# A change to a kernel

A Trainium2 kernel in Tile. Each change is traced through the code before it is run; then its result is given, and at the end why.

## The inputs

From the reference program:

~~~python
D_MODEL = 2048
BATCH = 1
SEQ = 256
DEPTH = 2
N_MIXERS = 2
N_ATTN = (DEPTH + 1) // 2
N_HGRN = DEPTH // 2
ATTN_HEAD_DIM = 64
ATTN_HEADS = D_MODEL // ATTN_HEAD_DIM
ATTN_KV_HEADS = ATTN_HEADS // 8
ATTN_GROUP = ATTN_HEADS // ATTN_KV_HEADS
WINDOW = 128
BLOCK = 128
ATTN_Q_DIM = ATTN_HEADS * ATTN_HEAD_DIM
ATTN_KV_DIM = ATTN_KV_HEADS * ATTN_HEAD_DIM
ATTN_IN_DIM = ATTN_Q_DIM + 2 * ATTN_KV_DIM
ATTN_SCALE = 1.0 / math.sqrt(ATTN_HEAD_DIM)
HGRN_EXPAND = 128
HGRN_HEADS = D_MODEL // HGRN_EXPAND
HGRN_DK = HGRN_EXPAND
HGRN_DV = D_MODEL // HGRN_HEADS
HGRN_FDIM = HGRN_HEADS * HGRN_DK
HGRN_IDIM = HGRN_HEADS * HGRN_DV
HGRN_IN_DIM = 2 * HGRN_FDIM + 2 * HGRN_IDIM
HGRN_SCALE = 1.0 / math.sqrt(HGRN_DK)
CHUNK = 64
D_FF = 4 * D_MODEL
N_MOD = 6
EPS = 1e-6
kernel_name = "hybrid_swa_hgrn2_block"
_first_inputs = setup_inputs
_narrow_inputs = setup_inputs
~~~

The reference program's inputs, by name, type and shape:

~~~text
x: float32 [1, 256, 2048]
c: float32 [1, 2048]
mod_w: float32 [2, 2048, 12288]
mod_b: float32 [2, 12288]
norm_mix: float32 [2, 2048]
norm_mlp: float32 [2, 2048]
attn_w_in: float32 [1, 2048, 2560]
attn_w_out: float32 [1, 2048, 2048]
attn_q_gain: float32 [1, 64]
attn_k_gain: float32 [1, 64]
attn_sinks: float32 [1, 32]
hgrn_w_in: float32 [1, 2048, 8192]
hgrn_w_out: float32 [1, 2048, 2048]
hgrn_o_gain: float32 [1, 16, 128]
hgrn_lb_logits: float32 [2, 2048]
mlp_w1: float32 [2, 2048, 8192]
mlp_w2: float32 [2, 8192, 2048]
~~~

## The kernel

This version passes the check below. Parts that the changes do not touch are left out, as marked.

~~~python
from contextlib import ExitStack
import concourse.bass as bass
import concourse.tile as tile
from concourse import mybir
from concourse._compat import with_exitstack
F32 = mybir.dt.float32
F32R = mybir.dt.float32r
I32 = mybir.dt.int32
AF = mybir.ActivationFunctionType
ALU = mybir.AluOpType
AX = mybir.AxisListType
P = 128
T = 256
D = 2048
KB = 16
F = 8192
NCHUNK = F // D
EPS = 1e-6
HEADS = 32
HD = 64
NQ = 16
HG = 16
NRAW = 5
LAG = 2
GA = 12
DT = 3
DV = 1
UN = 3
NB = 4
NW = 5
NCST = 553
class Queue:
    def __init__(self, tc, engine, last, pin):
        self.tc, self.engine, self.last, self.pin = tc, engine, last, pin
    def __getattr__(self, name):
        fn = getattr(self.engine, name)
        def call(*args, **kw):
            r = fn(*args, **kw)
            if self.pin and self.last:
                self.tc.add_manual_dep(
                    r.ins, self.last[-1],
                    mybir.DependencyInfo(mybir.DependencyClass.NoSync, mybir.DependencyReason.DATA),
                    reason="issue order")
            self.last[:] = [r.ins.name]
            return r
        return call
@with_exitstack
def trunk(ctx, tc, a, out):
    nc = tc.nc
    dve, act, sp, pool_q = nc.vector, nc.scalar, nc.sync, nc.gpsimd
    last = []
    pe, pep = Queue(tc, nc.tensor, last, False), Queue(tc, nc.tensor, last, True)
    const = ctx.enter_context(tc.tile_pool(name="const", bufs=1))
    wpool = ctx.enter_context(tc.tile_pool(name="wpool", bufs=NW))
    xpool = ctx.enter_context(tc.tile_pool(name="xpool", bufs=1))
    tmp = ctx.enter_context(tc.tile_pool(name="tmp", bufs=2))
    psum = ctx.enter_context(tc.tile_pool(name="psum", bufs=1, space=bass.MemoryType.PSUM))
    cst = const.tile([P, NCST], F32, tag="cst", name="cst")
    sp.dma_start(out=cst, in_=a["cst"])
    cond = const.tile([P, D], F32, tag="cond", name="cond")
    xt = [xpool.tile([P, 4, T], F32, tag=f"x{k}", name=f"x{k}") for k in range(4)]
    X = [xt[k // 4][:, k % 4, :] for k in range(KB)]
    col = iter(range(0, NCST))
    def part(n):
        c = next(col)
        for _ in range(n - 1):
            next(col)
        return cst[:, c:c + n]
# ... lines 69 to 76 left out
    ones = const.tile([P, P], F32, tag="ones", name="ones")
    dve.memset(ones, 1.0)
    epsc = const.tile([P, 1], F32, tag="epsc", name="epsc")
    dve.memset(epsc, EPS)
    mods = const.tile([P, 2, 96], F32, tag="mods", name="mods")
    cth = const.tile([P, KB], F32, tag="cth", name="cth")
# ... lines 83 to 85 left out
    for i in range(4):
        cd = tmp.tile([P, 4, P], F32, tag="w", name="cd", bufs=3)
        for j in range(4):
            dve.tensor_scalar(out=cd[:, j, :], in0=ident, scalar1=ccol[:, 4 * i + j:4 * i + j + 1],
                              scalar2=None, op0=ALU.mult)
        cb = psum.tile([P, 2 * T], F32, tag="mm", name="cb", bufs=3)
        pe.matmul(cb, lhsT=ones, rhs=cd, start=True, stop=True)
        act.copy(out=cond[:, i * 2 * T:(i + 1) * 2 * T], in_=cb)
    lb = const.tile([P, HG], F32, tag="lb", name="lb")
    om = const.tile([P, HG], F32, tag="om", name="om")
# ... lines 96 to 107 left out
    def rsqrt(v, y, t, b):
        dve.tensor_scalar(out=y.bitcast(I32), in0=v.bitcast(I32), scalar1=-0.5,
                          scalar2=float(0x5F3759DF), op0=ALU.mult, op1=ALU.add)
        dve.tensor_scalar(out=b, in0=v, scalar1=-0.5, scalar2=None, op0=ALU.mult)
        for _ in range(3):
            dve.tensor_tensor(out=t, in0=y, in1=y, op=ALU.mult)
            dve.tensor_tensor(out=t, in0=t, in1=b, op=ALU.mult)
            dve.scalar_tensor_tensor(out=y, in0=t, scalar=1.5, in1=y, op0=ALU.add, op1=ALU.mult)
    seq = []
    wpos = []
    def put(items, mod_items=(), per=None):
        mod_items = list(mod_items)
        n = len(items)
        done = 0
        for i, it in enumerate(items):
            want = -(-len(mod_items) * (i + 1) // n) if per is None else min(len(mod_items), per(i))
            while done < want:
                seq.append(mod_items[done])
                done += 1
            wpos.append(len(seq))
            seq.append(("w", len(wpos) - 1, it))
        seq.extend(mod_items[done:])
    def mods_of(l, which, k0=0, n=KB):
        return [("m", l, which * 16 + j) for j in range(k0, k0 + n)]
    def two(l, w1, w2, k0, n):
        return [e for p in zip(mods_of(l, w1, k0, n), mods_of(l, w2, k0, n)) for e in p]
    def gsets(sets_, base):
        return [("g", l, w * 16 + k, q, a["mod_g"][base + s, q])
                for s, (l, w, k) in enumerate(sets_) for q in range(4)]
    SH1, SC1, G1, SH2, SC2, G2 = range(6)
    KH = KB // 2
    seq += two(0, SC1, SH1, 0, KH)
    put([a["ain"][0, i] for i in range(10)], two(0, SC1, SH1, KH, KH), per=lambda i: (3 * i) // 2)
    put([a["ain"][1, i] for i in range(10)],
        gsets([(0, G1, 4 * s) for s in range(4)], 0), per=lambda i: 4 * ((i + 1) // 2) if i < 9 else 16)
    put([a["aout"][n] for n in range(16)],
        gsets([(0, w, k) for k in (0, 4) for w in (SC2, SH2)], 4) + two(0, SC2, SH2, KH, KH),
        per=lambda i: GA if i < 2 else GA + (i - 1) * (32 - GA) // 14)
    put([a["m1h"][0, i] for i in range(8)])
    put([a["m1h"][1, i] for i in range(8)])
    rest = []
    for c in range(NCHUNK):
        if c > 0:
            rest += [a["mlp1a"][(c - 1) * 16 + n] for n in range(16)]
        rest += [a["mlp2"][0, n * NCHUNK + c] for n in range(16)]
    put(rest, mods_of(0, G2) + two(1, SC1, SH1, 0, KB) + mods_of(1, G1))
    put([a["hin"][i] for i in range(64)], two(1, SC2, SH2, 0, KB))
    put([a["hout"][n] for n in range(16)])
    rest = []
    for c in range(NCHUNK):
        rest += [a["mlp1b"][c * 16 + n] for n in range(16)]
        rest += [a["mlp2"][1, n * NCHUNK + c] for n in range(16)]
    put(rest, mods_of(1, G2), per=lambda i: i // 4 + 1)
    raws = {}
    st = {"load": 0, "prep": 0, "w": 0}
    W = {}
    ready = set()
    def load_to(p):
        while st["load"] <= p and st["load"] < len(seq):
            e = seq[st["load"]]
            r = wpool.tile([P, D], F32, tag="raw", name="raw", bufs=NRAW)
            sp.dma_start(out=r, in_=a["mod_w"][e[1], e[2]] if e[0] == "m" else e[-1])
            raws[st["load"]] = r
            st["load"] += 1
    load_to(1)
    for k in range(4):
        sp.dma_start(out=xt[k], in_=a["x"][k])
    def prep_one():
        p = st["prep"]
        load_to(p)
        e = seq[p]
        r = raws.pop(p)
        if e[0] == "m":
            dve.tensor_tensor_reduce(out=r, in0=r, in1=cond, scale=1.0, scalar=0.0,
                                     op0=ALU.mult, op1=ALU.add,
                                     accum_out=mods[:, e[1], e[2]:e[2] + 1])
        elif e[0] == "g":
            gemv(*e[1:4], r)
        else:
            W[e[1]] = []
            for i in range(2):
                part = r[:, i * (D // 2):(i + 1) * (D // 2)]
                wh = wpool.tile([P, D // 2], F32R, tag="wh", name="wh")
                wl = wpool.tile([P, D // 2], F32R, tag="wl", name="wl")
                act.copy(out=wh, in_=part)
                dve.tensor_tensor(out=wl, in0=part, in1=wh.bitcast(F32), op=ALU.subtract)
                W[e[1]].append((wh, wl))
        st["prep"] += 1
        if e[0] == "m":
            ready.add(e[1:])
        load_to(p + NRAW)
    def gemv(l, col, q, r):
        if q == 0:
            st["gv"] = mmtile()
        gv = st["gv"]
        for k in range(4):
            pe.matmul(gv[32 * k:32 * k + 32, :], lhsT=cst[:, 4 * q + k:4 * q + k + 32],
                      rhs=r[:, k * 2 * T:(k + 1) * 2 * T], start=(q == 0), stop=(q == 3))
        if q == 3:
            row = wt(2 * T)
            act.copy(out=row, in_=gv)
            def fin():
                tp = psum.tile([P, 4, P], F32, tag="sm", name="gt", bufs=1)
                for j in range(4):
                    pep.transpose(tp[:, j, :], row[:, j * P:(j + 1) * P], ident)
                dve.tensor_reduce(out=mods[:, l, col:col + 4],
                                  in_=tp.rearrange("p j (g c) -> p j g c", c=32)[:, :, :, 0],
                                  axis=AX.X, op=ALU.add)
                ready.update((l, col + j) for j in range(4))
            fin()
    def prep_mods(l, which, upto=KB):
        while any((l, which * 16 + k) not in ready for k in range(upto)):
            if any(e[0] == "m" and e[1:] == (l, which * 16 + k) or e[0] == "g" and e[1] == l
                   and 0 <= which * 16 + k - e[2] < 4
                   for k in range(upto) for e in seq[st["prep"]:]):
                prep_one()
            else:
                hook()
    class Feed:
        def __init__(self, l, half, rbs):
            self.a, self.k, self.H = (l, half, rbs), 0, []
        def poll(self, upto=KB):
            l, half, rbs = self.a
            while self.k < upto and all((l, w * 16 + self.k + j) in ready for j in range(2)
                                        for w in ((SH1, SC1) if half == 0 else (SH2, SC2))):
                mod_prep(l, half, self.k, 2)
                for j in range(2):
                    self.H.append(make_h(l, half, rbs, self.k + j, 0))
                self.k += 2
        def need(self, upto):
            while self.k < upto:
                l, half, _ = self.a
                sh, sc = (SH1, SC1) if half == 0 else (SH2, SC2)
                prep_mods(l, sh, self.k + 2)
                prep_mods(l, sc, self.k + 2)
                self.poll(upto)
    def ahead(extra):
        w = min(st["w"] + extra, len(wpos) - 1)
        while st["prep"] <= wpos[w]:
            prep_one()
    bg = []
    bgst = {"slot": 0, "n": 0}
    def later(delay, fn):
        bg.append((bgst["slot"] + delay, bgst["n"], fn))
        bgst["n"] += 1
        bg.sort(key=lambda e: (e[0], e[1]))
    def hook():
        bgst["slot"] += 1
        while bg and bg[0][0] <= bgst["slot"]:
            bg.pop(0)[2]()
    def flush():
        while bg:
            hook()
    def mmtile():
        return psum.tile([P, 2 * T], F32, tag="mm", name="mm", bufs=3)
    def wtile(key, kb):
        wh, wl = W[key][kb // KH]
        c = slice((kb % KH) * P, (kb % KH + 1) * P)
        return wh[:, c], wl[:, c]
    def mm_std(op, evac, count=1, fold=False):
        keys = list(range(st["w"], st["w"] + count))
        ahead(count - 1)
        pss = [mmtile() for _ in keys]
        for kb in range(KB):
            while op[kb] is None:
                hook()
            for i, key in enumerate(keys):
                wh, wl = wtile(key, kb)
                if fold:
                    three(pss[i][:, :T], wh, wl, op[kb], kb == 0, kb == KB - 1)
                else:
                    pe.matmul(pss[i], lhsT=wh, rhs=op[kb][:, :2 * T], start=(kb == 0), stop=False)
                    pe.matmul(pss[i][:, :T], lhsT=wl, rhs=op[kb][:, :T], start=False,
                              stop=(kb == KB - 1))
                if (kb * count + i) % 4 == 3:
                    hook()
        for i, key in enumerate(keys):
            evac(pss[i])
            W.pop(key)
        st["w"] += count
        ahead(LAG - 1)
    def three(ps, wh, wl, o, first, last):
        pe.matmul(ps, lhsT=wh, rhs=o[:, :T], start=first, stop=False)
        pe.matmul(ps, lhsT=wh, rhs=o[:, T:2 * T], start=False, stop=False)
        pe.matmul(ps, lhsT=wl, rhs=o[:, :T], start=False, stop=last)
    def mm_u(op, evac):
        key = st["w"]
        ahead(0)
        ps = mmtile()
        for kb in range(KB):
            wh, wl = wtile(key, kb)
            u = op[kb]
            pe.matmul(ps[:, :T + 2], lhsT=wh, rhs=u[:, :T + 2], start=(kb == 0), stop=False)
            pe.matmul(ps[:, :T], lhsT=wh, rhs=u[:, T + 2:], start=False, stop=False)
            pe.matmul(ps[:, :T + 2], lhsT=wl, rhs=u[:, :T + 2], start=False, stop=(kb == KB - 1))
            if kb % 4 == 3:
                hook()
        sc = tmp.tile([P, 1], F32, tag="swc", name="swc", bufs=4)
        dve.tensor_reduce(out=sc, in_=ps[:, T:T + 2], axis=AX.X, op=ALU.add)
        evac(ps[:, :T], sc)
        W.pop(key)
        st["w"] += 1
        ahead(LAG - 1)
    def mm_half(op, half, evac):
        key = st["w"]
        ahead(0)
        ps = mmtile()
        for u in range(2):
            wh, wl = W[key][u]
            for k in range(KH):
                three(ps[:, u * T:(u + 1) * T], wh[:, k * P:(k + 1) * P], wl[:, k * P:(k + 1) * P],
                      op[half * KH + k], k == 0, k == KH - 1)
                if k % 4 == 3:
                    hook()
        evac(ps)
        W.pop(key)
        st["w"] += 1
        ahead(LAG - 1)
    def mm_v(op, half, ps, first, last):
        key = st["w"]
        ahead(0)
        for k in range(KH):
            wh, wl = W[key][k // 4]
            c = slice((k % 4) * T, (k % 4 + 1) * T)
            o = op[half * KH + k]
            for b in range(2):
                f = first and k == 0 and b == 0
                hs = slice(b * P, (b + 1) * P)
                ls = slice(T + b * P, T + (b + 1) * P)
                d = ps[:, b * T:(b + 1) * T]
                pe.matmul(d, lhsT=o[:, hs], rhs=wh[:, c], start=f, stop=False)
                pe.matmul(d, lhsT=o[:, ls], rhs=wh[:, c], start=False, stop=False)
                pe.matmul(d, lhsT=o[:, hs], rhs=wl[:, c], start=False,
                          stop=(last and k == KH - 1 and b == 1))
            if k % 2 == 1:
                hook()
        W.pop(key)
        st["w"] += 1
    def wt(cols=T, name="w"):
        return tmp.tile([P, cols], F32, tag="w", name=name, bufs=3)
    def total(ps, out_t):
        t = wt()
        act.copy(out=t, in_=ps[:, T:])
        dve.tensor_tensor(out=out_t, in0=ps[:, :T], in1=t, op=ALU.add)
    def hilo(opt, src_t):
        act.copy(out=opt[:, :T], in_=src_t)
        dve.tensor_tensor(out=opt[:, T:2 * T], in0=src_t, in1=opt[:, :T].bitcast(F32), op=ALU.subtract)
    nstate = {}
    def norm_add(kb):
        sq = wt()
        act.activation(out=sq, in_=X[kb], func=AF.Square)
        if kb == 0:
            nstate["ss"] = psum.tile([P, T], F32, tag="pv", name="ss", bufs=1)
        g = slice((kb % 4) * 32, (kb % 4 + 1) * 32)
        pe.matmul(nstate["ss"][g, :], lhsT=ones[:, :32], rhs=sq, start=(kb < 4), stop=(kb >= 12))
        if kb == KB - 1:
            nstate["sc"] = wt()
            act.copy(out=nstate["sc"], in_=nstate["ss"])
    def norm_rstd():
        ss = psum.tile([P, 2], F32, tag="sm", name="sst", bufs=1)
        for b in range(2):
            pe.matmul(ss[:, b:b + 1], lhsT=nstate["sc"][:, b * P:(b + 1) * P], rhs=quad,
                      start=True, stop=True)
        sm = tmp.tile([P, 8], F32, tag="nsm", name="nsm")
        dve.tensor_scalar(out=sm[:, 0:2], in0=ss, scalar1=1.0 / D, scalar2=EPS,
                          op0=ALU.mult, op1=ALU.add)
        rsqrt(sm[:, 0:2], sm[:, 2:4], sm[:, 4:6], sm[:, 6:8])
        dg = tmp.tile([P, T], F32, tag="dg", name="dg", bufs=1)
        for b in range(2):
            dve.tensor_scalar(out=dg[:, b * P:(b + 1) * P], in0=ident, scalar1=sm[:, 2 + b:3 + b],
                              scalar2=None, op0=ALU.mult)
        nstate["dg"] = dg
    def norm_bcast():
        rb = psum.tile([P, T], F32, tag="sm", name="rb", bufs=1)
        pe.matmul(rb, lhsT=ones, rhs=nstate["dg"], start=True, stop=True)
        rbs = tmp.tile([P, T], F32, tag="rbs", name="rbs", bufs=1)
        act.copy(out=rbs, in_=rb)
        return rbs
    def norm_finish():
        norm_rstd()
        return norm_bcast()
    gsc = const.tile([P, 4, KB], F32, tag="gsc", name="gsc")
    def mod_bias(l, which, k0=0, n=KB):
        s = mods[:, l, which * 16 + k0: which * 16 + k0 + n]
        dve.tensor_tensor(out=s, in0=s, in1=modb[:, l, which * 16 + k0: which * 16 + k0 + n],
                          op=ALU.add)
    def mod_prep(l, half, k0=0, n=KB):
        sh, sc = (SH1, SC1) if half == 0 else (SH2, SC2)
        mod_bias(l, sh, k0, n)
        mod_bias(l, sc, k0, n)
        g = l * 2 + half
        dve.scalar_tensor_tensor(out=gsc[:, g, k0:k0 + n],
                                 in0=mods[:, l, sc * 16 + k0: sc * 16 + k0 + n], scalar=1.0,
                                 in1=gains[:, g, k0:k0 + n], op0=ALU.add, op1=ALU.mult)
    def make_h(l, half, rbs, kb, s):
        sh = SH1 if half == 0 else SH2
        g = l * 2 + half
        t = tmp.tile([P, T], F32, tag="ht", name="ht", bufs=2)
        dve.scalar_tensor_tensor(out=t, in0=X[kb], scalar=gsc[:, g, kb:kb + 1], in1=rbs,
                                 op0=ALU.mult, op1=ALU.mult)
        shc = mods[:, l, sh * 16 + kb: sh * 16 + kb + 1]
        h = optile(sets[s], kb)
        act.activation(out=h[:, :T], in_=t, func=AF.Identity, bias=shc)
        dve.scalar_tensor_tensor(out=h[:, T:2 * T], in0=t, scalar=shc, in1=h[:, :T].bitcast(F32),
                                 op0=ALU.add, op1=ALU.subtract)
        return h
    sets = ["h", "o"]
    def optile(s, kb, dt=F32R):
        return xpool.tile([P, 2 * T + 2], dt, tag=f"{s}{kb}", name=f"{s}{kb}")
    def make_u(l, half, kb):
        g = gsc[:, l * 2 + half, kb:kb + 1]
        u = optile(sets[0], kb)
        act.activation(out=u[:, :T], in_=X[kb], func=AF.Copy, scale=g)
        act.copy(out=u[:, T:T + 2], in_=ustate["sw"][:, kb, :].bitcast(F32))
        dve.scalar_tensor_tensor(out=u[:, T + 2:], in0=X[kb], scalar=g, in1=u[:, :T].bitcast(F32),
                                 op0=ALU.mult, op1=ALU.subtract)
        return u
    def start_u(l, half):
        sh = SH1 if half == 0 else SH2
        c = mods[:, l, sh * 16: sh * 16 + KB]
        sw = tmp.tile([P, KB, 2], F32R, tag="sw", name="swt", bufs=1)
        act.copy(out=sw[:, :, 0], in_=c)
        dve.tensor_tensor(out=sw[:, :, 1], in0=c, in1=sw[:, :, 0].bitcast(F32), op=ALU.subtract)
        ustate["sw"] = sw
        ustate["next"] = (l, half)
        ustate["U"] = [None] * KB
    def resid(l, which, n, ps):
        dve.scalar_tensor_tensor(out=X[n], in0=ps[:, :T], scalar=mods[:, l, which * 16 + n: which * 16 + n + 1],
                                 in1=X[n], op0=ALU.mult, op1=ALU.add)
    def evac_res(l, which, n):
        def f(ps):
            resid(l, which, n, ps)
            finish_x(n)
        return f
    ustate = {"U": None, "next": None}
    def finish_x(n):
        if ustate["next"] is not None:
            ustate["U"][n] = make_u(*ustate["next"], n)
        if n < KB - 1:
            later(2, lambda: norm_add(n))
        elif ustate["next"] is None:
            norm_add(n)
    for k in range(KB):
        norm_add(k)
    rbs = norm_finish()
    feed = Feed(0, 0, rbs)
    feed.need(KH)
    H = feed.H
    ahead(LAG - 1)
    O = [None] * KB
    with tc.tile_pool(name="attn", bufs=2) as ap:
        dist = ap.tile([P, T], F32, tag="dist", name="dist", bufs=1)
        pool_q.dma_start(out=dist, in_=a["dist"])
        kz = [ap.tile([P, 2, T], F32, tag=f"kz{g}", name=f"kz{g}", bufs=1) for g in range(4)]
        for t in kz:
            dve.memset(t, 0.0)
        vnat = ap.tile([P, 2, T], F32, tag="vnat", name="vnat", bufs=1)
        kqs = ap.tile([P, 1], F32, tag="kqs", name="kqs", bufs=1)
        dve.scalar_tensor_tensor(out=kqs, in0=kq[:, 0:1], scalar=HD ** -0.5, in1=kq[:, 1:2],
                                 op0=ALU.mult, op1=ALU.mult)
        sl = [slice(hh * HD, (hh + 1) * HD) for hh in range(2)]
        cut = [slice(0, P), slice(P, 384)]
        qts = {}
        rq = {}
        nsink = sink
        dve.tensor_scalar(out=nsink, in0=sink, scalar1=-1.0, scalar2=None, op0=ALU.mult)
        def flat(t):
            return t.rearrange("p a b -> p (a b)")
        def head_rstd(sqs, mul):
            ss = psum.tile([P, T], F32, tag="sm", name="ssq", bufs=1)
            for u, sq in enumerate(sqs):
                pep.matmul(ss[32 * u:32 * u + 32, :], lhsT=sel, rhs=sq, start=True, stop=True)
            n = 32 * len(sqs)
            sc = wt()
            act.copy(out=sc[:n], in_=ss[:n])
            box = {}
            def fin():
                tp = psum.tile([P, 2, P], F32, tag="sm", name="sst", bufs=1)
                for b in range(2):
                    pep.transpose(tp[:, b, :n], sc[:n, b * P:(b + 1) * P], ident[:n, :n])
                v = ap.tile([P, 4, 8], F32, tag="qw", name="qw", bufs=2)
# ... lines 489 to 498 left out
        def evac_k(ps, part):
            ks = ap.tile([P, 2 * T], F32, tag="qt", name="ks", bufs=3)
            dve.tensor_tensor(out=ks, in0=ps, in1=part, op=ALU.add)
            sq = wt(2 * T)
            act.activation(out=sq, in_=ks, func=AF.Square)
            def f1():
                fin = head_rstd([sq[:, u * T:(u + 1) * T] for u in range(2)], inv)
                later(1, lambda: f2(fin))
            def f2(fin):
                r = fin()
                rx = wt(2 * T)
                dve.tensor_copy(out=rx.rearrange("p (c d) -> p c d", d=HD),
                                in_=r[:, :8].unsqueeze(2).to_broadcast([P, 8, HD]))
                later(1, lambda: f3(rx))
            def f3(rx):
                rb = psum.tile([P, 2 * T], F32, tag="sm", name="rbk", bufs=1)
                for i in range(4):
                    pep.matmul(rb[:, i * P:(i + 1) * P], lhsT=rx[:, i * P:(i + 1) * P], rhs=ident,
                              start=True, stop=True)
                kn = ap.tile([P, 2, T], F32, tag="qt", name="kn", bufs=3)
                dve.scalar_tensor_tensor(out=flat(kn), in0=ks, scalar=kqs[:, 0:1], in1=rb,
                                         op0=ALU.mult, op1=ALU.mult)
                for g in range(4):
                    j, hh = divmod(g, 2)
                    act.copy(out=kz[g][sl[hh], hh, :], in_=kn[sl[hh], j, :])
                    pool_q.dma_start(out=kz[g][sl[1 - hh], 1 - hh, :], in_=kn[sl[hh], j, :])
            later(1, f1)
        def evac_q(i, ps, part):
            qt = ap.tile([P, 2 * T], F32, tag="qt", name="qt", bufs=3)
            dve.tensor_tensor(out=qt, in0=ps, in1=part, op=ALU.add)
            sq = wt(2 * T)
            act.activation(out=sq, in_=qt, func=AF.Square)
            for u in range(2):
                qts[2 * i + u] = qt[:, u * T:(u + 1) * T]
            sqs = [sq[:, u * T:(u + 1) * T] for u in range(2)]
            def f1():
                fin = head_rstd(sqs, slope2[:, 4 * i:4 * i + 4])
                later(1, lambda: f2(fin))
            def f2(fin):
                rq[i] = fin()
                for j in range(2):
                    later(1 + 2 * j, lambda n=2 * i + j: pair(n))
            later(1, f1)
        def pair(n):
            g, r = n // 4, n % 2
            qt = qts.pop(n)
            S1 = psum.tile([P, 2, T], F32, tag="sA", name="S1", bufs=2)
            S0 = psum.tile([P, 2, P], F32, tag="sA", name="S0", bufs=2)
            pep.matmul(S0, lhsT=qt[:, :P], rhs=kz[g][:, :, :P], start=True, stop=True)
            pep.matmul(S1, lhsT=qt[:, P:], rhs=kz[g], start=True, stop=True)
            Ss = [S0, S1]
            sm = ap.tile([P, 5, 4], F32, tag="asm", name="asm", bufs=2)
            m, nm, es, l, ri = (sm[:, i, :] for i in range(5))
            L = ap.tile([P, 2, 384], F32, tag="L", name="L", bufs=2)
            Ls = [L[:, hh, :] for hh in range(2)]
            for hh in range(2):
                for b in range(2):
                    c = 4 * r + 2 * b + hh
                    dve.scalar_tensor_tensor(out=Ls[hh][:, cut[b]], in0=Ss[b][:, hh, :],
                                             scalar=rq[n // 2][:, c:c + 1], in1=dist[:, P * (1 - b):],
                                             op0=ALU.mult, op1=ALU.add)
            for b in range(2):
                dve.tensor_reduce(out=m.rearrange("p (h b) -> p h b", b=2)[:, :, b],
                                  in_=L[:, :, cut[b]], axis=AX.X, op=ALU.max)
            def heads(t):
                return t.rearrange("p (h b) -> p h b", b=2)
            def per_head(t):
                return t[:, 2 * n:2 * n + 2].unsqueeze(2).to_broadcast([P, 2, 2])
            dve.tensor_tensor(out=heads(nm), in0=heads(m), in1=per_head(nslope), op=ALU.mult)
            dve.tensor_tensor(out=heads(nm), in0=heads(nm), in1=per_head(nsink), op=ALU.min)
            dve.tensor_tensor(out=heads(es), in0=heads(nm), in1=per_head(nsink), op=ALU.subtract)
            act.activation(out=es, in_=es, func=AF.Exp)
            for hh in range(2):
                for b in range(2):
                    i = 2 * hh + b
                    act.activation(out=Ls[hh][:, cut[b]], in_=Ls[hh][:, cut[b]], func=AF.Exp,
                                   scale=2.0 ** (-8.0 * (2 * n + hh + 1) / HEADS),
                                   bias=nm[:, i:i + 1], accum_out=l[:, i:i + 1])
            dve.tensor_tensor(out=l, in0=l, in1=es, op=ALU.add)
            dve.reciprocal(out=ri, in_=l)
            for hh in range(2):
                for b in range(2):
                    i = 2 * hh + b
                    if b == 0:
                        act.activation(out=Ls[hh][:, cut[b]], in_=Ls[hh][:, cut[b]], func=AF.Copy,
                                       scale=ri[:, i:i + 1])
                    else:
                        dve.tensor_scalar(out=Ls[hh][:, cut[b]], in0=Ls[hh][:, cut[b]],
                                          scalar1=ri[:, i:i + 1], scalar2=None, op0=ALU.mult)
            later(DT, lambda: pair_t(n, Ls))
        def pair_t(n, Ls):
            PTs = []
            for hh in range(2):
                pt = psum.tile([P, 384], F32, tag="pt", name="pt", bufs=1)
                for i in range(3):
                    pep.transpose(pt[:, i * P:(i + 1) * P], Ls[hh][:, i * P:(i + 1) * P], ident)
                PT = tmp.tile([P, 384], F32, tag="ht", name="PT", bufs=2)
                act.copy(out=PT, in_=pt)
                PTs.append(PT)
            later(DV, lambda: pair_v(n, PTs))
        def pair_v(n, PTs):
            g = n // 4
            pv = psum.tile([P, T], F32, tag="pv", name="pv", bufs=1)
            vc = slice(g * HD, (g + 1) * HD)
            for hh in range(2):
                pep.matmul(pv[sl[hh], :], lhsT=vnat[:, 0, vc], rhs=PTs[hh][:, :T],
                          start=True, stop=False)
            for hh in range(2):
                pep.matmul(pv[sl[hh], P:], lhsT=vnat[:, 1, vc], rhs=PTs[hh][:, T:],
                          start=False, stop=True)
            o = optile("o", n)
            hilo(o, pv)
            O[n] = o
        parts = []
        for p in range(10):
            part = optile("o", p if p < 6 else p + 6, F32)[:, :2 * T]
            parts.append(part)
            if p == 1:
                ps = mmtile()
                mm_v(H, 0, ps, True, True)
                act.copy(out=part, in_=ps)
                ahead(LAG - 1)
                feed.poll()
            else:
                mm_half(H, 0, lambda ps: act.copy(out=part, in_=ps))
                feed.poll()
        feed.need(KB)
        ahead(LAG - 1)
        for p in range(10):
            if p == 0:
                mm_half(H, 1, lambda ps: evac_k(ps, parts[0]))
            elif p == 1:
                ps = mmtile()
                mm_v(H, 1, ps, True, True)
                dve.tensor_tensor(out=flat(vnat), in0=ps, in1=parts[1], op=ALU.add)
                ahead(LAG - 1)
            else:
                mm_half(H, 1, lambda ps: evac_q(p - 2, ps, parts[p]))
        first_out = {}
        def ev0(j):
            def f(ps):
                if j == 0:
                    mod_bias(0, G1)
                evac_res(0, G1, j)(ps)
            return f
        cnt = iter(range(2))
        mm_std(O, lambda ps: ev0(next(cnt))(ps), count=2, fold=True)
        flush()
    for n in range(2, KB):
        mm_std(O, evac_res(0, G1, n), fold=True)
    flush()
    def mlp_layer(l, H, last):
        mp_name = f"mlp{l}"
        with tc.tile_pool(name=mp_name, bufs=1) as mp:
            acc2 = [None] * 8
            acc = [None] * KB
            def acc_tile(n):
                if n % 2 == 0:
                    acc2[n // 2] = mp.tile([P, 2 * T], F32, tag=f"acc{n // 2}", name=f"acc{n // 2}")
                acc[n] = acc2[n // 2][:, (n % 2) * T:(n % 2 + 1) * T]
            def relu2(A, n, t):
                dve.scalar_tensor_tensor(out=t, in0=t, scalar=0.0, in1=t, op0=ALU.max, op1=ALU.mult)
                A[n] = optile(sets[1], n)
                hilo(A[n], t)
            def evac1(A, n):
                def f(ps):
                    t = wt()
                    total(ps, t)
                    relu2(A, n, t)
                return f
            def evac2(c, n):
                def f(ps):
                    if c == 0:
                        acc_tile(n)
                        total(ps, acc[n])
                        return
                    t = wt()
                    act.copy(out=t, in_=ps[:, T:])
                    dve.tensor_tensor(out=acc[n], in0=acc[n], in1=t, op=ALU.add)
                    dve.tensor_tensor(out=acc[n], in0=ps[:, :T], in1=acc[n], op=ALU.add)
                    if c == NCHUNK - 1:
                        dve.scalar_tensor_tensor(
                            out=X[n], in0=acc[n], scalar=mods[:, l, G2 * 16 + n: G2 * 16 + n + 1],
                            in1=X[n], op0=ALU.mult, op1=ALU.add)
                        if last:
                            act.dma_start(out=out[n], in_=X[n])
                        else:
                            finish_x(n)
                return f
            for c in range(NCHUNK):
                A = [None] * KB
                n0 = 0
                if c == 0 and l == 0:
                    rbs = norm_finish()
                    feed = Feed(0, 1, rbs)
                    feed.need(KH)
                    H = feed.H
                    ahead(LAG - 1)
                    parts = []
                    for p in range(8):
                        part = mp.tile([P, 2 * T], F32, tag=f"acc{p}", name=f"part{p}")
# ... lines 700 to 705 left out
                        def ev(ps):
                            t2 = wt(2 * T)
                            dve.tensor_tensor(out=t2, in0=ps, in1=parts[p], op=ALU.add)
                            for u in range(2):
                                relu2(A, 2 * p + u, t2[:, u * T:(u + 1) * T])
                        mm_half(H, 1, ev)
                    n0 = 16
                elif c == 0:
                    H, n0 = start_phase(l, 1, UN,
                                        lambda i: mp.tile([P, T], F32, tag=f"ud{i}", name=f"ud{i}"),
# ... lines 716 to 735 left out
    def start_phase(l, half, count, alloc, sink):
        U = ustate["U"]
        ustate["next"] = None
        sets.reverse()
        H, done, box = [], [], {}
        def more_h(n):
            for k in range(len(H), min(KB, n)):
                H.append(make_h(l, half, box["rbs"], k, 0))
        def s2():
            box["rbs"] = norm_bcast()
        def s1():
            norm_rstd()
            later(NB, s2)
        def s0():
            norm_add(KB - 1)
            later(1, s1)
        later(1, s0)
        def evac():
            while done:
                i, ps, sc = done.pop(0)
                t = alloc(i)
                dve.tensor_tensor(out=t, in0=ps, in1=box["rbs"], op=ALU.mult)
                dve.tensor_scalar(out=t, in0=t, scalar1=sc, scalar2=None, op0=ALU.add)
                sink(i, t)
# ... lines 760 to 768 left out
    hp = hpool.enter_context(tc.tile_pool(name="hgrn", bufs=1))
    cmask = hp.tile([P, T], I32, tag="cmask", name="cmask")
    pool_q.dma_start(out=cmask, in_=a["cmask"])
    at = [hp.tile([P, T], F32, tag=f"at{i}", name=f"at{i}") for i in range(2)]
    aps = [psum.tile([P, T], F32, tag="sA", name="A", bufs=2) for _ in range(2)]
    for t in at + aps:
        dve.memset(t, 0.0)
    O = [None] * KB
    fk, gts, vns, cur = {}, {}, {}, {}
    def htile(name, bufs=1, cols=T):
        return hp.tile([P, cols], F32, tag=name, name=name, bufs=bufs)
    def c4(t):
        return t.rearrange("p (c s) -> p c s", s=64)
    def c2(t):
        return t.rearrange("p (c s) -> p c s", s=P)
    def f_tile(h):
        if h % 2 == 0:
            cur["fl"] = htile("fl", 2, 2 * T)
            cur["kk"] = htile("kk", 2, 2 * T)
        c = slice((h % 2) * T, (h % 2 + 1) * T)
        fk[h] = (cur["fl"][:, c], cur["kk"][:, c])
        return fk[h][0]
    def g_tile(h):
        gts[h] = htile("g", 3)
        return gts[h]
# ... lines 794 to 807 left out
    def evac_g(h):
        g = gts[h]
        th = wt()
        act.activation(out=th, in_=g, func=AF.Tanh, scale=0.5)
        dve.scalar_tensor_tensor(out=g, in0=th, scalar=1.0, in1=g, op0=ALU.add, op1=ALU.mult)
        dve.tensor_scalar(out=g, in0=g, scalar1=0.5, scalar2=ogain[:, h:h + 1],
                          op0=ALU.mult, op1=ALU.mult)
    def evac_hq(h, ps):
# ... lines 816 to 822 left out
        bp = tmp.tile([P, T], F32, tag="dg", name="bp", bufs=1)
        bx = tmp.tile([P, T], F32, tag="ht", name="bx", bufs=2)
# ... lines 825 to 845 left out
    def stage1(h, qa, ka, bx, kd, qb):
        A = aps[h % 2]
        tp = psum.tile([P, P], F32, tag="pt", name="tp", bufs=1)
# ... lines 849 to 862 left out
    def stage2(h, kt, qb):
        vn = vns[h // 2]
        vc = slice((h % 2) * P, (h % 2 + 1) * P)
        up = psum.tile([P, P], F32, tag="pt", name="up", bufs=1)
        pep.matmul(up, lhsT=kt, rhs=vn[:, 0, vc], start=True, stop=True)
        S = htile("S", 1, P)
        act.copy(out=S, in_=up)
        on = psum.tile([P, 2, P], F32, tag="pv", name="on", bufs=1)
        A = at[h % 2]
# ... lines 872 to 875 left out
    def stage3(h, on, qb, S):
        pep.matmul(on[:, 1, :], lhsT=qb, rhs=S, start=False, stop=True)
        sm = tmp.tile([P, 8], F32, tag="hsm", name="hsm", bufs=2)
        ob = tmp.tile([P, T], F32, tag="rbs", name="ob", bufs=1)
# ... lines 880 to 889 left out
    def stage4(h, ob):
        ot = psum.tile([P, T], F32, tag="sm", name="ot", bufs=1)
        for b in range(2):
            pep.transpose(ot[:, b * P:(b + 1) * P], ob[:, b * P:(b + 1) * P], ident)
        g = gts.pop(h)
        dve.tensor_tensor(out=g, in0=ot, in1=g, op=ALU.mult)
        O[h] = optile(sets[1], h)
        hilo(O[h], g)
    def evac_fg(r, h, ps):
        if r < 2:
            total(ps, f_tile(h))
            evac_f(h)
        else:
            total(ps, g_tile(h))
            evac_g(h)
    H, n0 = start_phase(1, 0, UN, lambda i: f_tile(i) if i < 2 else g_tile(i - 2),
                        lambda i, t: evac_f(i) if i < 2 else evac_g(i - 2))
    for i in range(n0, 64):
        G, r = divmod(i, 8)
        if r < 2:
            mm_std(H, lambda ps: evac_fg(0, 2 * G + r, ps))
        elif r in (2, 6):
            mm_std(H, lambda ps: evac_fg(2, 2 * G + (r - 2) // 4, ps))
        elif r == 3:
            ps = mmtile()
            mm_v(H, 0, ps, True, False)
            ahead(LAG - 1)
        elif r == 4:
            mm_v(H, 1, ps, False, True)
            vn = hp.tile([P, 2, T], F32, tag="vn", name="vn", bufs=2)
            act.copy(out=vn.rearrange("p a b -> p (a b)"), in_=ps)
            vns[G] = vn
            ahead(LAG - 1)
        else:
            mm_std(H, lambda ps: evac_hq(2 * G + (r - 5) // 2, ps))
    mod_bias(1, G1)
    prep_mods(1, SH2)
    prep_mods(1, SC2)
    mod_prep(1, 1)
    start_u(1, 1)
    cnt = iter(range(2))
    mm_std(O, lambda ps: evac_res(1, G1, next(cnt))(ps), count=2, fold=True)
    flush()
    hpool.close()
    for n in range(2, KB):
        mm_std(O, evac_res(1, G1, n), fold=True)
    flush()
    mlp_layer(1, None, True)
def layout(inputs):
    import numpy as np
    def units(w, nk):
        k, n = w.shape
        u = w.reshape(nk, KB, P, n // P, P).transpose(3, 0, 2, 1, 4)
        return np.ascontiguousarray(u.reshape((n // P) * nk, P, D))
    f = np.float32
    i = {k: np.asarray(v) for k, v in inputs.items()}
    r = {}
    r["x"] = np.ascontiguousarray(i["x"][0].T.reshape(4, 4, P, T).transpose(0, 2, 1, 3))
    def gset(col):
        g = i["mod_w"][0][:, col * P:(col + 4) * P].reshape(4, 4, P, 2 * T)
        return g.transpose(0, 2, 1, 3).reshape(4, P, D)
    r["mod_g"] = np.stack([gset(c) for c in (32, 36, 40, 44, 64, 48, 68, 52)])
    r["mod_w"] = np.ascontiguousarray(i["mod_w"].transpose(0, 2, 1).reshape(2, 96, P, D))
    gs = np.stack([i["norm_mix"][0], i["norm_mlp"][0], i["norm_mix"][1], i["norm_mlp"][1]])
    def halves(u):
        n = u.shape[0]
        v = u.reshape(n // 2, 2, P, 2, D // 2).transpose(3, 0, 2, 1, 4)
        return np.ascontiguousarray(v.reshape(2, n // 2, P, D))
    def vpairs(w):
        v = w.reshape(2, KB // 2, P, w.shape[1] // T, T).transpose(3, 0, 2, 1, 4)
        return np.ascontiguousarray(v.reshape(-1, 2, P, D))
    win = i["attn_w_in"][0]
    kp = halves(units(win[:, D:D + T], 1))
    qp = halves(units(win[:, :D], 1))
    vp = vpairs(win[:, D + T:]).transpose(1, 0, 2, 3)
    r["ain"] = np.concatenate([kp, vp, qp], 1)
    r["aout"] = units(i["attn_w_out"][0], 1)
    hu = units(i["hgrn_w_in"][0], 1)
    hv = vpairs(i["hgrn_w_in"][0][:, 2 * D:3 * D])
    hs = []
    for h in range(0, HG, 2):
        hs += [hu[16 + h], hu[17 + h], hu[48 + h], hv[h // 2, 0], hv[h // 2, 1], hu[h],
               hu[49 + h], hu[h + 1]]
    r["hin"] = np.stack(hs)
    r["hout"] = units(i["hgrn_w_out"][0], 1)
    m1 = units(i["mlp_w1"][0], 1)
    r["m1h"] = halves(m1[:16])
    r["mlp1a"] = np.ascontiguousarray(m1[16:])
    r["mlp1b"] = units(i["mlp_w1"][1], 1)
    r["mlp2"] = np.stack([units(i["mlp_w2"][l], NCHUNK) for l in range(2)])
    kg, qg = i["attn_k_gain"][0], i["attn_q_gain"][0]
    sel = np.zeros((P, 2), f)
    sel[:HD, 0] = 1
    sel[HD:, 1] = 1
    slope = 2.0 ** (-8.0 * np.arange(1, HEADS + 1) / HEADS)
    rows = np.concatenate([i["attn_sinks"][0], (-slope).astype(f), (slope * slope / HD).astype(f),
                           np.full(4, 1.0 / HD, f)])
    cst = [i["c"].reshape(KB, P).T, np.eye(P, dtype=f), sel,
           (np.arange(P) % 32 == 0).astype(f).reshape(P, 1),
           np.stack([np.concatenate([kg, kg]), np.concatenate([qg, qg])], 1),
           i["hgrn_o_gain"][0].T,
           np.broadcast_to(rows, (P, rows.size)),
           i["hgrn_lb_logits"].reshape(2, HG, P).transpose(2, 0, 1).reshape(P, 2 * HG),
           gs.reshape(4, KB, P).transpose(2, 0, 1).reshape(P, 4 * KB),
           i["mod_b"].reshape(2, 96, P).transpose(2, 0, 1).reshape(P, 192)]
    r["cst"] = np.concatenate(cst, 1)
    q = np.arange(P)[:, None]
    s = np.arange(P)[None, :]
    ok = s <= q
    cur = np.where(ok, -(q - s), -3e38)
    prev = np.where(s > q, -(q + P - s), -3e38)
    r["dist"] = np.concatenate([prev, cur], 1).astype(f)
    cm = np.arange(P)[:, None] <= np.arange(P)[None, :]
    r["cmask"] = np.concatenate([cm, cm], 1).astype(np.int32)
    return r
def kernel(**inputs):
# ... lines 1006 to 1008 left out
    r = layout(inputs)
    nc = bacc.Bacc("TRN2", target_bir_lowering=False, num_devices=1)
    arrays, a = {}, {}
    for name, v in r.items():
        key = f"in_{name}_dram"
        arrays[key] = v
        a[name] = nc.dram_tensor(key, v.shape, mybir.dt.from_np(v.dtype), kind="ExternalInput").ap()
    out = nc.dram_tensor("out_dram", (KB, P, T), F32, kind="ExternalOutput").ap()
    with tile.TileContext(nc) as tc:
        trunk(tc, a, out)
    res = run_bass_kernel_spmd(nc, [arrays], core_ids=[0])
    o = np.asarray(res.results[0]["out_dram"]).reshape(D, T)
    return np.ascontiguousarray(o.T).reshape(1, T, D)
~~~

## The check

Each version is built for the chip and then run in the instruction-level simulator with its race detector on. The run must end, and the outputs must be finite and agree with the reference within bounds. A version can fail by a data race, a semaphore race, a deadlock, NaN or inf, wrong values, a read of memory that it has not written, or a refusal by the build. The simulator fills memory that was never written with NaN and refuses most reads of bytes that still belong to an earlier tile. Tile gives a tile its slot at its first write; tiles of one tag take their slots in the order in which the code first writes them, while other ready work may be reordered; a deadlock over slots is found when the kernel is built.

## Change 1, to the kernel above

~~~diff
--- before.py
+++ after.py
@@ -29,6 +29,8 @@
 NB = 4
 NW = 5
 NCST = 553
+HK = 0
+DP = 2
 class Queue:
     def __init__(self, tc, engine, last, pin):
         self.tc, self.engine, self.last, self.pin = tc, engine, last, pin
@@ -137,9 +139,10 @@
     SH1, SC1, G1, SH2, SC2, G2 = range(6)
     KH = KB // 2
     seq += two(0, SC1, SH1, 0, KH)
-    put([a["ain"][0, i] for i in range(10)], two(0, SC1, SH1, KH, KH), per=lambda i: (3 * i) // 2)
-    put([a["ain"][1, i] for i in range(10)],
-        gsets([(0, G1, 4 * s) for s in range(4)], 0), per=lambda i: 4 * ((i + 1) // 2) if i < 9 else 16)
+    put([a["ain"][i] for i in range(10)], two(0, SC1, SH1, KH, 4), per=lambda i: i - 1)
+    put([a["ainq"][0, i] for i in range(5)], two(0, SC1, SH1, KH + 4, 4), per=lambda i: 2 * i)
+    put([a["ainq"][1, i] for i in range(5)], gsets([(0, G1, 4 * s) for s in range(4)], 0),
+        per=lambda i: (0, 4, 8, 12, 16)[i])
     put([a["aout"][n] for n in range(16)],
         gsets([(0, w, k) for k in (0, 4) for w in (SC2, SH2)], 4) + two(0, SC2, SH2, KH, KH),
         per=lambda i: GA if i < 2 else GA + (i - 1) * (32 - GA) // 14)
@@ -246,7 +249,7 @@
         while st["prep"] <= wpos[w]:
             prep_one()
     bg = []
-    bgst = {"slot": 0, "n": 0}
+    bgst = {"slot": 0, "n": 0, "pair": 0}
     def later(delay, fn):
         bg.append((bgst["slot"] + delay, bgst["n"], fn))
         bgst["n"] += 1
@@ -323,22 +326,42 @@
         W.pop(key)
         st["w"] += 1
         ahead(LAG - 1)
+    def mm_quarter(op, k0, natural, evacs):
+        key = st["w"]
+        ahead(0)
+        for j in range(2):
+            ps = mmtile()
+            wh, wl = W[key][j]
+            if natural[j]:
+                for k in range(4):
+                    v_step(ps, wh, wl, k, op[k0 + k], k == 0, k == 3)
+                    if k % 2 == 1:
+                        hook()
+            else:
+                for u in range(2):
+                    for k in range(4):
+                        c = slice((4 * u + k) * P, (4 * u + k + 1) * P)
+                        three(ps[:, u * T:(u + 1) * T], wh[:, c], wl[:, c], op[k0 + k], k == 0, k == 3)
+                    hook()
+            evacs[j](ps)
+        W.pop(key)
+        st["w"] += 1
+        ahead(LAG - 1)
+    def v_step(ps, wh, wl, k, o, first, last):
+        c = slice(k * T, (k + 1) * T)
+        for b in range(2):
+            hs = slice(b * P, (b + 1) * P)
+            ls = slice(T + b * P, T + (b + 1) * P)
+            d = ps[:, b * T:(b + 1) * T]
+            pe.matmul(d, lhsT=o[:, hs], rhs=wh[:, c], start=(first and b == 0), stop=False)
+            pe.matmul(d, lhsT=o[:, ls], rhs=wh[:, c], start=False, stop=False)
+            pe.matmul(d, lhsT=o[:, hs], rhs=wl[:, c], start=False, stop=(last and b == 1))
     def mm_v(op, half, ps, first, last):
         key = st["w"]
         ahead(0)
         for k in range(KH):
             wh, wl = W[key][k // 4]
-            c = slice((k % 4) * T, (k % 4 + 1) * T)
-            o = op[half * KH + k]
-            for b in range(2):
-                f = first and k == 0 and b == 0
-                hs = slice(b * P, (b + 1) * P)
-                ls = slice(T + b * P, T + (b + 1) * P)
-                d = ps[:, b * T:(b + 1) * T]
-                pe.matmul(d, lhsT=o[:, hs], rhs=wh[:, c], start=f, stop=False)
-                pe.matmul(d, lhsT=o[:, ls], rhs=wh[:, c], start=False, stop=False)
-                pe.matmul(d, lhsT=o[:, hs], rhs=wl[:, c], start=False,
-                          stop=(last and k == KH - 1 and b == 1))
+            v_step(ps, wh, wl, k % 4, op[half * KH + k], first and k == 0, last and k == KH - 1)
             if k % 2 == 1:
                 hook()
         W.pop(key)
@@ -469,6 +492,7 @@
         cut = [slice(0, P), slice(P, 384)]
         qts = {}
         rq = {}
+        kdone, open_pairs = [], []
         nsink = sink
         dve.tensor_scalar(out=nsink, in0=sink, scalar1=-1.0, scalar2=None, op0=ALU.mult)
         def flat(t):
@@ -522,8 +546,11 @@
                     j, hh = divmod(g, 2)
                     act.copy(out=kz[g][sl[hh], hh, :], in_=kn[sl[hh], j, :])
                     pool_q.dma_start(out=kz[g][sl[1 - hh], 1 - hh, :], in_=kn[sl[hh], j, :])
+                kdone.append(True)
             later(1, f1)
         def evac_q(i, ps, part):
+            while len(qts) > 2 or not kdone or i > 0 and i - 1 not in rq:
+                hook()
             qt = ap.tile([P, 2 * T], F32, tag="qt", name="qt", bufs=3)
             dve.tensor_tensor(out=qt, in0=ps, in1=part, op=ALU.add)
             sq = wt(2 * T)
@@ -540,6 +567,11 @@
                     later(1 + 2 * j, lambda n=2 * i + j: pair(n))
             later(1, f1)
         def pair(n):
+            if len(open_pairs) > 1 or bgst["slot"] < bgst["pair"]:
+                later(1, lambda: pair(n))
+                return
+            open_pairs.append(n)
+            bgst["pair"] = bgst["slot"] + DP
             g, r = n // 4, n % 2
             qt = qts.pop(n)
             S1 = psum.tile([P, 2, T], F32, tag="sA", name="S1", bufs=2)
@@ -595,6 +627,7 @@
                 PT = tmp.tile([P, 384], F32, tag="ht", name="PT", bufs=2)
                 act.copy(out=PT, in_=pt)
                 PTs.append(PT)
+            open_pairs.remove(n)
             later(DV, lambda: pair_v(n, PTs))
         def pair_v(n, PTs):
             g = n // 4
@@ -622,18 +655,28 @@
             else:
                 mm_half(H, 0, lambda ps: act.copy(out=part, in_=ps))
                 feed.poll()
-        feed.need(KB)
-        ahead(LAG - 1)
-        for p in range(10):
-            if p == 0:
-                mm_half(H, 1, lambda ps: evac_k(ps, parts[0]))
-            elif p == 1:
-                ps = mmtile()
-                mm_v(H, 1, ps, True, True)
-                dve.tensor_tensor(out=flat(vnat), in0=ps, in1=parts[1], op=ALU.add)
-                ahead(LAG - 1)
-            else:
-                mm_half(H, 1, lambda ps: evac_q(p - 2, ps, parts[p]))
+        def add_part(p):
+            def f(ps):
+                dve.tensor_tensor(out=parts[p], in0=ps, in1=parts[p], op=ALU.add)
+            return f
+        def done_part(p):
+            def f(ps):
+                if p == 0:
+                    evac_k(ps, parts[0])
+                elif p == 1:
+                    dve.tensor_tensor(out=flat(vnat), in0=ps, in1=parts[1], op=ALU.add)
+                else:
+                    evac_q(p - 2, ps, parts[p])
+            return f
+        for s_, fin_part in enumerate((add_part, done_part)):
+            k0 = KH + 4 * s_
+            feed.need(k0 + 4)
+            ahead(LAG - 1)
+            for e in range(5):
+                mm_quarter(H, k0, (False, e == 0), (fin_part(2 * e), fin_part(2 * e + 1)))
+                feed.poll()
+                for _ in range(HK if s_ == 1 else 0):
+                    hook()
         first_out = {}
         def ev0(j):
             def f(ps):
@@ -959,10 +1002,15 @@
         v = w.reshape(2, KB // 2, P, w.shape[1] // T, T).transpose(3, 0, 2, 1, 4)
         return np.ascontiguousarray(v.reshape(-1, 2, P, D))
     win = i["attn_w_in"][0]
-    kp = halves(units(win[:, D:D + T], 1))
-    qp = halves(units(win[:, :D], 1))
-    vp = vpairs(win[:, D + T:]).transpose(1, 0, 2, 3)
-    r["ain"] = np.concatenate([kp, vp, qp], 1)
+    ku, qu, wv = units(win[:, D:D + T], 1), units(win[:, :D], 1), win[:, D + T:]
+    vp = vpairs(wv).transpose(1, 0, 2, 3)
+    r["ain"] = np.concatenate([halves(ku)[0], vp[0], halves(qu)[0]], 0)
+    def quarter(k0):
+        c = slice(k0 * P, (k0 + 4) * P)
+        kv = [*ku[:, :, c], wv[k0 * P:(k0 + 4) * P].reshape(4, P, T).transpose(1, 0, 2).reshape(P, 4 * T)]
+        q = qu[:, :, c].reshape(4, 4, P, 4 * P).transpose(0, 2, 1, 3).reshape(4, P, D)
+        return np.concatenate([np.concatenate(kv, 1)[None], q], 0)
+    r["ainq"] = np.stack([quarter(8), quarter(12)])
     r["aout"] = units(i["attn_w_out"][0], 1)
     hu = units(i["hgrn_w_in"][0], 1)
     hv = vpairs(i["hgrn_w_in"][0][:, 2 * D:3 * D])
~~~

### Trace

**Step 1. Hunks in order.**
- Constants `HK = 0`, `DP = 2`.
- Sequence: `ain` becomes 10 flat units, and `ainq` [2][5] replaces the second half. The SC1/SH1 and G1 preparation entries are re-spaced.
- `bgst` gains `"pair"`.
- `mm_quarter` and `v_step` are new, and `mm_v` calls `v_step`. These touch tag `mm` and the `wh`/`wl` tiles.
- Attention: lists `kdone`, `open_pairs`; waiting loop in `evac_q`; gate in `pair`; removal in `pair_t`.
- Second projection loop: two passes of five quarter units, with partial sums added into `parts` (tags `o0..o5`, `o12..o15`).
- `layout`: `ain` and `ainq`.

**Step 2. Host layout against device slices.** `ku` is (2,128,2048), with column `kb*128+out`. `ku[:, :, c]` with c = `k0*P:(k0+4)*P` gives two blocks of 512. The V part is (128,1024), with column k*256+out. Concatenated this is 2048, so half 0 is K and half 1 is V, matching `natural = (False, e == 0)` at e=0.
K slice `(4*u+k)*P` is unit u, block k0+k, and meets `op[k0 + k]`. V slice `k*T` agrees too.
For Q, `reshape(4, 4, P, 4*P).transpose(0, 2, 1, 3)` puts Q tiles 4(e-1)..4(e-1)+3 in unit e. Half j, u is tile 4(e-1)+2j+u. The evacuation is p=2e+j, i=p-2, and `qts[2*i+u]` is the same number. First halves: `halves(ku)[0]` (1), `vp[0]` (1), `halves(qu)[0]` (8), 10 units in all. Shapes and indices agree.

**Step 3. PSUM flags.** In `v_step`, start is `first and b == 0`. With first = (k==0), exactly one start occurs per bank and b=1 finds clear bits and overwrites, as the Trainium skill describes for groups on disjoint columns. Would `mm_v` differ? It passes `first and k == 0` and `last and k == KH - 1`, the same booleans as the removed lines.
In the non-natural branch u=0 finishes all 12 matmuls before u=1 starts, so clearing the bank's bits loses no later accumulation. Data is kept, as the skill states. Closed.

**Step 4. Sequence and weight slots.** First put: `per` gives -1,0,1,...,8, so at i=0 `done < want` is false, and all 8 entries precede weight 9. `ainq[0]`: 0,2,4,6,8, so the last modulators precede weight 14. `ainq[1]`: 0,4,8,12,16, complete G1 sets of four.
Could `feed.need` prepare weights beyond the five `wh` slots? `feed.need(12)` runs at w=10, after weight 11 was prepared, so columns 8..11 are already ready and `prep_mods` does nothing. `feed.need(16)` runs at w=15, when weight 16 is prepared, past weight 14. Held: two keys, four `wh`. Weights total 10+5+5=20, as before, so `aout` begins at key 20.
`feed.H` is the same list as `H`, so it has 12 and then 16 entries.

**Step 5. Partial sums.** `add_part` writes `parts[p]` in place from PSUM plus SBUF on the Vector engine, fp32, one PSUM input: legal. All ten parts are written in the first loop. Closures take p as an argument. p=1 in pass 1 writes `vnat` from `ps` plus `parts[1]`.

**Step 6. Background schedule, first trips.** Count slots from the start of pass 1; every half gives two hooks.
- K evacuated after slot 2; f1 at 3, f2 at 4, `vnat` written after 4, f3 and `kdone` at 5.
- `evac_q(0)` after 6; f1 at 7; f2 at 8 queues pair 0 at 9, pair 1 at 11.
- `evac_q(1)` after 8: `qts` has 2, rq[0] exists, passes.
- Slot 9: pair 0, `bgst["pair"]`=11, pair_t(0) at 12. Slot 10: rq[1]; pair 2 at 11, pair 3 at 13.
- `evac_q(2)`: `qts` has 3, one hook. Slot 11: pair 1 opens; pair 2 sees two open and is delayed. `qts` is {2,3}, passes.
- Slot 12: pair_t(0); pair 2 blocked since 12 < 13. Slot 13: pair 3 was queued earlier and opens first; pair_v(0); rq[2].
- `evac_q(3)`: `qts` {2,4,5}; slot 14 pair_t(1); slot 15 pair 2 opens; passes.

Pair 3 runs before pair 2. Does order matter? `O[n]` is indexed by n, and `mm_std` has `while op[kb] is None: hook()`.

**Step 7. Middle trip and end.** Slot 16 pair_t(3); 17 pair_v(3), pair 5, rq[3]; 18 pair_t(2); 19 pair_v(2), pair 4, then `evac_q(4)` with `qts` {6,7}. The pattern repeats every four slots. Does the waiting loop always end? Each open pair has a queued pair_t which removes itself, and blocked pairs requeue one slot later; each hook advances the slot. No endless loop. After `evac_q(7)` the remaining pairs drain in the first `mm_std`, then `flush`.

**Step 8. Slots under this order.**
- `qt` (3): ks, kn, q0, q1 takes ks's slot, read finally by f3 at 5; q2 takes kn's, read at 5; q3 takes q0's, whose readers, pairs 0 and 1, were emitted at 9 and 11; q4 takes q1's, pairs 2 and 3 at 15 and 13. Good.
- rq tiles `qw` (2): q2's at 13 replaces q0's (pairs done by 11); q3's at 17 replaces q1's (done by 15).
- `L` (2): at most two pairs are open, and `open_pairs.remove(n)` follows the transposes that read L.
- `ht` (2): openings are two slots apart, so pair_v reads its PTs one slot after pair_t, before the next pair_t. `make_h` is finished by `feed.need(16)`.
- `o` tags: O[5] at slot 21 replaces part 5, read by `evac_q(3)` at 15; O[3] at 17 replaces part 3, read by `evac_q(1)` at 8. O[12..15] follow the reads of parts 6..9 by `evac_q(4..7)`.

**Step 9. Other shared tags.** Hooks inside `evac_q` run with `ps` held and unread. Do they take `mm`? The printed tasks use `sm`, `sA`, `pt`, `pv`; `gemv` is only reached from `prep_one`, not from a hook. `w` (3): between sq and its reader at most one `ahead` adds one gemv row, consumed at once. `pv` as the `ss` accumulator starts only after O is complete. Bodies of `fin` and `head_rstd` are partly left out; their calls are unchanged.

**Step 10. Reads before writes.** pair 0 reads `kz` after f3, enforced by `not kdone`; pair_v(0) at 13 follows `vnat` after 4. Tile orders the DMAs into `kz` by its own dependencies. G1 modulators precede weight 19, ahead of `mod_bias(0, G1)`.

**Step 11. Weighing.** No fault followed from the printed lines. The riskiest new thing is the out-of-order pairing over `qt`, `qw` and the `o` tags; `while len(qts) > 2 or not kdone or i > 0 and i - 1 not in rq` together with `len(open_pairs) > 1` closes it. The forecast is a pass, with some doubt left for a slot cycle in unseen lines.

Verdict before the run: it passes the check (chance of passing: 88 in 100).

### Result

The version passed the check.

## Why change 1 passed

A near version deadlocked:

~~~text
DeadlockException: Deadlock detected!
Tile pt_2013 (needed by I-2014, InstMatmult from kernel.py::39) is waiting for a slot of tag 'pt' (without tag= or offset=, a tile's tag is its name) of pool 'psum' (bufs=1); all of that tag's slots are held by pt_2007.
Tile PT_2011 (needed by I-2012, InstTensorCopy from kernel.py::618) is waiting for a slot of tag 'ht' of pool 'tmp' (bufs=2); all of that tag's slots are held by PT_1999, PT_2005.
Tile L_1957 (needed by I-1958, InstTensorScalarPtr from kernel.py::579) is waiting for a slot of tag 'L' (without tag= or offset=, a tile's tag is its name) of pool 'attn' (bufs=2); all of that tag's slots are held by L_1791, L_1923.
[cut]
~~~

From that version to this one:

~~~diff
--- before.py
+++ after.py
@@ -31,4 +31,5 @@
 NCST = 553
 HK = 0
+DP = 2
 class Queue:
     def __init__(self, tc, engine, last, pin):
@@ -249,5 +250,5 @@
             prep_one()
     bg = []
-    bgst = {"slot": 0, "n": 0}
+    bgst = {"slot": 0, "n": 0, "pair": 0}
     def later(delay, fn):
         bg.append((bgst["slot"] + delay, bgst["n"], fn))
@@ -492,4 +493,5 @@
         qts = {}
         rq = {}
+        kdone, open_pairs = [], []
         nsink = sink
         dve.tensor_scalar(out=nsink, in0=sink, scalar1=-1.0, scalar2=None, op0=ALU.mult)
@@ -545,6 +547,9 @@
                     act.copy(out=kz[g][sl[hh], hh, :], in_=kn[sl[hh], j, :])
                     pool_q.dma_start(out=kz[g][sl[1 - hh], 1 - hh, :], in_=kn[sl[hh], j, :])
+                kdone.append(True)
             later(1, f1)
         def evac_q(i, ps, part):
+            while len(qts) > 2 or not kdone or i > 0 and i - 1 not in rq:
+                hook()
             qt = ap.tile([P, 2 * T], F32, tag="qt", name="qt", bufs=3)
             dve.tensor_tensor(out=qt, in0=ps, in1=part, op=ALU.add)
@@ -563,4 +568,9 @@
             later(1, f1)
         def pair(n):
+            if len(open_pairs) > 1 or bgst["slot"] < bgst["pair"]:
+                later(1, lambda: pair(n))
+                return
+            open_pairs.append(n)
+            bgst["pair"] = bgst["slot"] + DP
             g, r = n // 4, n % 2
             qt = qts.pop(n)
@@ -618,4 +628,5 @@
                 act.copy(out=PT, in_=pt)
                 PTs.append(PT)
+            open_pairs.remove(n)
             later(DV, lambda: pair_v(n, PTs))
         def pair_v(n, PTs):
~~~

The riskiest place is the attention pairs. The old half units called `hook()` four times per `evac_q`; the quarter units call it twice, so pairs come due twice as fast, while `L` and `ht` keep two slots and `pt` one.

In the near version, counted by the printed delays, two pairs open in one slot and their two `pair_t` calls fall in one later slot. The second `pair_t` needs a third `ht` tile before `pair_v` has read the first two. This matches the message: the copy into `PT_2011` waits for `PT_1999` and `PT_2005`, so `pt_2007` stays held and `pt_2013` cannot start. `L_1957`, waiting behind `L_1791` and `L_1923`, likely closes the ring: `pair_v` is pinned behind a later pair's score matmuls, which need `sA` tiles that the blocked `L` writes would free. The message is cut and names no pair numbers, so that last link is inferred.

The gate in `pair` prevents both. `bgst["pair"] = bgst["slot"] + DP` keeps openings two slots apart, so `pair_v`, due `DV` = 1 slot after `pair_t`, is issued before the next `pair_t`. `len(open_pairs) > 1`, with `open_pairs.remove(n)` after the transposes, keeps at most two `L` tiles live. The deciding rule comes from the message and the stated slot order: a tile's first write waits until an earlier tile's slot is free.

On a chip. No chip run of this version is shown, and a pass in the simulator leaves that open.

The trace in hindsight. The forecast was right. Step 8 decided it: at most two pairs open for `L`, and "openings are two slots apart" for `ht`; the slot counts of steps 6 and 7, recounted, carry it. Step 11 names the limits on `qts` and `open_pairs` but leaves out `DP`, which step 8 had used. One clause of step 9 is false: the `ahead` after unit `e` = 3 of the second pass prepares weight 20, and `GA` = 12 places twelve `g` entries before it, so three gemv rows, not one, fall between the `sq` of `evac_q(5)` and its reader. Each row is read by its own `fin()` at once, so the three `w` slots still suffice. Step 9 rested partly on left-out bodies of `fin` and `head_rstd`; the pass settles its doubt about a slot cycle there for the build.

To carry over. When a loop's units are split so that fewer background slots pass per evacuation, recount how many multi-stage tasks are open at once, and check for each tag that the freeing stage is issued before the tile that needs its slot.
